# A change to a kernel

A Trainium2 kernel in raw Bass. Each change is traced through the code before it is run; then its result is given, and at the end why.

## The inputs

From the reference program:

~~~python
D_MODEL = 2048
BATCH = 1
SEQ = 256
DEPTH = 1
MLA_HEADS = 8
QK_NOPE = 128
QK_ROPE = 64
V_HEAD = 128
Q_LORA = 512
KV_LORA = 512
ROPE_THETA = 10000.0
SWA_Q_HEADS = 16
SWA_KV_HEADS = 2
SWA_GROUP = SWA_Q_HEADS // SWA_KV_HEADS
SWA_HEAD_DIM = 64
WINDOW = 128
BLOCK = 128
REL_BUCKETS = 32
REL_MAX_DIST = 128
MLP_HIDDEN = 4 * D_MODEL
EPS = 1e-6
MLA_WIDTH = MLA_HEADS * V_HEAD
SWA_WIDTH = SWA_Q_HEADS * SWA_HEAD_DIM
MIX_WIDTH = MLA_WIDTH + SWA_WIDTH
SWA_KV_WIDTH = SWA_KV_HEADS * SWA_HEAD_DIM
IN_WIDTH = Q_LORA + KV_LORA + QK_ROPE + SWA_WIDTH + 2 * SWA_KV_WIDTH
IN_SPLIT_POINTS = (
    Q_LORA,
    Q_LORA + KV_LORA,
    Q_LORA + KV_LORA + QK_ROPE,
    Q_LORA + KV_LORA + QK_ROPE + SWA_WIDTH,
    Q_LORA + KV_LORA + QK_ROPE + SWA_WIDTH + SWA_KV_WIDTH,
)
SGU_WIDTH = D_MODEL // 2
SGU_CHUNK = 128
SGU_GROUPS = 8
SGU_GROUP_DIM = SGU_WIDTH // SGU_GROUPS
HY_WIDTH = D_MODEL // 2
HY_ORDER = 2
HY_SHORT = 3
HY_EMB = 33
HY_BANDS = (HY_EMB - 1) // 2
def setup_inputs(seed=0):
    out = dict(first_inputs(seed))
    for name, value in second_inputs(seed + 1).items():
        if name != "x":
            out[name + "_2"] = value
    return out
def setup_inputs(seed=0):
    import zlib
    import numpy as np
    out = dict(_drawn_inputs(seed))
    spreads = {}
    factors = {'attn_norm': 3.325,
     'q_a_norm': 8.0,
     'kv_a_norm': 6.016,
     'sinks': 8.0,
     'b_ada_2': 8.0,
     'b_in_2': 8.0,
     'sgu_ln_g_2': 192.368,
     'sgu_ln_b_2': 200.0,
     'sgu_b_2': 200.0,
     'hy_conv_w_2': 2.876,
     'hy_conv_b_2': 8.0,
     'hy_w1_2': 7.767,
     'hy_b1_2': 8.0,
     'hy_w2_2': 6.526,
     'hy_b2_2': 8.0,
     'hy_freq_2': 8.0,
     'hy_w3_2': 5.813,
     'hy_skip_2': 2.994,
     'w_branch_b_2': 2.927,
     'b_o_2': 200.0,
     'ln1_b_2': 2.831,
     'b_m1_2': 8.0,
     'b_m2_2': 8.0,
     'ln2_b_2': 2.749,
     'sgu_w_2': 3.071}
    for name, (base, spread) in spreads.items():
        noise = np.random.default_rng([zlib.crc32(name.encode()), seed]).standard_normal(out[name].shape)
        drawn = base * np.exp(spread * noise) if base else spread * noise
        out[name] = __import__('jax').numpy.asarray(drawn.astype(out[name].dtype))
    for name, factor in factors.items():
        out[name] = (out[name] * factor).astype(out[name].dtype)
    return out
~~~

## The kernel

This version passes the check below. Parts that the changes do not touch are left out, as marked.

~~~python
import math
from contextlib import ExitStack
import concourse.bass as bass
import numpy as np
from concourse import mybir
F32 = mybir.dt.float32
F32R = mybir.dt.float32r
I32 = mybir.dt.int32
BF16 = mybir.dt.bfloat16
ALU = mybir.AluOpType
ACT = mybir.ActivationFunctionType
AX = mybir.AxisListType
P = 128
D = 2048
S = 256
NB = S // P
DC = D // P
# ... lines 18 to 21 left out
ROPE = 64
HALF = ROPE // 2
SWH = 16
SWD = 64
NPAIR = SWH // 2
# ... lines 27 to 29 left out
SGUC = 8
# ... lines 31 to 35 left out
TILE = 2048
RING = 5
HIGH = 3
T_IN, T_KR, T_QB, T_KVB, T_WOUT = 0, 18, 19, 22, 26
T_MLP1 = 42
T_Z = 170
T_BA, T_BB, T_WO, T_MLP2 = 242, 250, 258, 274
# ... lines 43 to 56 left out
U_IN, U_QB, U_KVB, U_WOUT, U_MLP1, U_Z = 0, 10, 16, 24, 32, 80
U_BA, U_BB, U_WO, U_MLP2, U_END = 116, 124, 132, 136, 184
QT, QU = 32, 12
UPT, UPU = 16, 8
# ... lines 61 to 63 left out
def stream_order():
    order, a = [("w", w) for w in range(T_MLP1 + 2)], 0
    for step in range(T_MLP1, N_TILES - 2):
        order.append(("w", step + 2))
        if step < T_Z:
            q, l = divmod(step - T_MLP1, QT)
            of = DEALT[q + 1] - DEALT[q]
            due = DEALT[q] + min(of, of * (l + 1) // (28 if q == 3 else 32))
        elif step < T_MLP2:
            due = DEALT[4] + min(80 - DEALT[4], max(0, step - T_BA + 5) // 2)
# ... lines 74 to 80 left out
ORDER = stream_order()
WHERE = {what: n for n, what in enumerate(ORDER)}
def place(w):
    return WHERE["w", w]
def job(w):
# ... lines 86 to 92 stand in the diff
        n, kq = WOUT_ORDER[w - T_WOUT]
        return "tok", U_WOUT + n + (4 if kq >= 2 else 0), 4 * kq
    if T_Z <= w < T_BA:
# ... lines 96 to 102 stand in the diff
        return "tok", U_WO + (w - T_WO) // 4, 4 * ((w - T_WO) % 4)
    t0, u0 = (T_MLP1, U_MLP1) if w < T_Z else (T_MLP2, U_MLP2)
    q, l = divmod(w - t0, QT)
    if w < t0 + 4:
        l = (0, 2, 1, 3)[l]
    if l < UPT:
        return "up", u0 + QU * q + l // 2, 8 * (l % 2)
# ... lines 110 to 130 stand in the diff
    ("attn_norm", 16), ("q_a_norm", 4), ("kv_a_norm", 4), ("mlp_norm", 16), ("final_norm", 16),
    ("b_ada", 96), ("b_in", 72), ("sgu_g", 8), ("sgu_b", 8), ("conv_w", 72), ("conv_b", 24),
    ("skip", 16), ("ln1_g", 16), ("ln1_b", 16), ("b_m1", 64), ("ln2_g", 16),
    ("ln2_b", 16), ("sinks", 16), ("hb1", 1), ("hb2", 1), ("freq", 1), ("inv", 1), ("thr", 1), ("negt", 2),
# ... lines 135 to 145 left out
def _program(nc, dram, out, ctx):
    names = {}
    def sem(name):
        if name not in names:
            names[name] = ctx.enter_context(nc.semaphore(name))
        return names[name]
    A0 = -(-nc.sbuf_base // 64) * 64
    ctx.enter_context(nc.sbuf_tensor("arena", [P, 53200], F32))
    def at(name, shape, dt, off):
        return nc.alloc_sbuf_tensor_at(name, shape, dt, offset=A0 + off)
    K = 1024
    stage = at("stage", [P, RING, TILE], F32, 0)
    w_lo = at("w_lo", [P, RING, TILE], F32R, 0)
    w_hi = at("w_hi", [P, HIGH, TILE], F32R, 40 * K)
# ... lines 160 to 162 left out
    H = 112 * K
    hs = at("hs", [P, DC, 2 * S], F32R, H)
    xin = at("xin", [P, DC, 2 * S], F32R, H)
# ... lines 166 to 191 left out
    F0 = 64 * K
    c_q = at("c_q", [P, LC, 2 * S], F32R, F0)
    c_kv = at("c_kv", [P, LC, 2 * S], F32R, F0 + 8 * K)
    c_raw = at("c_raw", [P, 2 * LC, S], F32, F0 + 16 * K)
# ... lines 196 to 201 stand in the diff
    rep = at("rep", [P, 3, P], F32, Z + 48 * K + 512)
    diag = at("diag", [P, NB, P], F32, F0 + 16 * K)
    bias = at("bias", [P, SWH, 3 * P], F32, Z)
    q_nope = at("q_nope", [P, NH, S], F32, Z)
# ... lines 206 to 208 left out
    q_rope = at("q_rope", [P, 4, S], F32, F0 + 16 * K)
    rope_tmp = at("rope_tmp", [P, 4, S], F32, F0 + 20 * K)
    k_swa = at("k_swa", [P, S], F32, Z + 32 * K)
    v_swa = at("v_swa", [P, S], F32, Z + 33 * K)
# ... lines 213 to 215 left out
    tev = at("tev", [P, 2, 2, S], F32, Z + 50 * K)
    r_x = at("r_x", [P, S], F32, Z + 38 * K)
# ... lines 218 to 221 left out
    prob_b = at("prob_b", [P, 2, 3 * P], F32, F0 + 28 * K)
# ... lines 223 to 226 left out
    ang = at("ang", [P, S], F32, F0 + 24 * K)
    turns = at("turns", [P, S], F32, F0 + 25 * K)
# ... lines 229 to 254 left out
    mixacc = at("mixacc", [P, DC, S], F32, H + 16 * K)
# ... lines 256 to 276 left out
    y_b = at("y_b", [P, SGUC, 2 * S], F32R, X0 + 16 * K)
# ... lines 278 to 281 left out
    cond_kept = nc.dram_tensor("cond_kept", (P, D), F32, kind="Internal").ap()
    gates = nc.dram_tensor("gates", (2, DC, P), F32, kind="Internal").ap()
    parked = nc.dram_tensor("parked", (P, NB, D), F32, kind="Internal").ap()
    spectra = nc.dram_tensor("spectra", (4, P, 4, 512), F32, kind="Internal").ap()
    ps = ctx.enter_context(nc.psum_tensor("ps", [P, 8, 512], F32))
# ... lines 287 to 292 left out
    loaded = [sem(f"weights_loaded_{i}") for i in range(RING)]
    hi_ready, lo_ready = sem("hi_ready"), sem("lo_ready")
    tile_done = sem("tile_done")
    cross_ready, squared, act_hi = sem("cross_ready"), sem("squared"), sem("act_hi")
    psum_free = [sem(f"psum_free_{i}") for i in range(2)]
    evac_done = sem("evac_done")
    ada_mac = sem("ada_mac")
    def since(name, what):
        return {"normed": 4, "scaled": 3, "hi": 5, "lo": 5}.get(what, 4) * ("f", "ln1", "ln2").index(name)
    def acc(u):
        b = 2 * (u % 2)
        return ps[:, b:b + 2, 0:S]
    def summed(e, u, w):
        if T_QB <= w < T_WOUT and u % 2 == 0:
            e.wait_ge(sem("half_done"), w - T_QB + 1)
        else:
            e.wait_ge(tile_done, w + 1)
# ... lines 310 to 317 stand in the diff
        return ps[:, b:b + 2, :].rearrange("p b (h s) -> p (b h) s", h=2)
    def block(n):
        return slice(512 * n, 512 * n + 512)
    blk = ctx.enter_context(nc.Block())
    @blk.sync
    def _(sp):
        ws = dram["wstream"]
        def load(n):
            m = columns_of(ORDER[n][1]) if ORDER[n][0] == "w" else TILE
            sp.dma_start(stage[:, n % RING, 0:m], ws[n][:, 0:m]).then_inc(loaded[n % RING], 16)
# ... lines 328 to 338 left out
        for n in range(RING, len(ORDER)):
            kind, k = ORDER[n - RING]
            if kind == "w":
                sp.wait_ge(tile_done, k + 1)
# ... lines 343 to 351 left out
    def _(pool):
# ... lines 353 to 372 left out
        def load_w3(i):
            n, half = divmod(i, 2)
# ... lines 375 to 386 left out
        pool.wait_ge(tile_done, T_Z)
# ... lines 388 to 419 left out
        pool.wait_ge(evac_done, U_WO)
        pool.dma_start(bm_row[:], dram["bm_row"]).then_inc(sem("bm_loaded"), 16)
        pool.wait_ge(evac_done, U_MLP2)
# ... lines 423 to 431 left out
    def _(pe):
        def weights_moved(w, rhs, k0, nj, u, off, first, last, ready):
            for j in range(nj):
# ... lines 435 to 437 left out
                for c in range(2):
                    a = off + (j * 2 + c) * P
                    o2 = acc(u)[:, c]
                    hi, lo = w_hi[:, w % HIGH, a:a + P], w_lo[:, place(w) % RING, a:a + P]
# ... lines 442 to 445 left out
        def narrow(w, rhs, u):
            for k in range(DC):
                o2 = acc(u)[0:ROPE, 0]
                a = slice(k * ROPE, k * ROPE + ROPE)
                hi, lo = w_hi[:, w % HIGH, a], w_lo[:, place(w) % RING, a]
# ... lines 451 to 454 left out
        def both_halves(w, rhs, k0, nj, u, first, last, ready, hook):
            for j in range(nj):
                k = k0 + j
# ... lines 458 to 463 left out
                hi = [w_hi[:, w % HIGH, (j * 2 + c) * P:(j * 2 + c) * P + P] for c in range(2)]
                lo = [w_lo[:, place(w) % RING, (j * 2 + c) * P:(j * 2 + c) * P + P] for c in range(2)]
                if end:
                    for c in range(2):
                        pe.matmul(out[c][:, S:2 * S], lo[c], rhs[:, k, 0:S], start=False, stop=False)
                for c in range(2):
                    mm = pe.matmul(out[c], hi[c], rhs[:, k, :], start=(first and j == 0), stop=end)
                if not end:
                    for c in range(2):
                        mm = pe.matmul(out[c][:, S:2 * S], lo[c], rhs[:, k, 0:S], start=False, stop=False)
            return mm
        def tokens_apart(w, rhs, k0, u):
            for t in range(NB):
                for j in range(4):
                    k = k0 + j
                    a = j * 512
                    hi, lo = w_hi[:, w % HIGH, a:a + 512], w_lo[:, place(w) % RING, a:a + 512]
                    o2 = ps[:, 2 * (u % 2) + t, :]
                    x_hi, x_lo = rhs[:, k, t * P:t * P + P], rhs[:, k, S + t * P:S + t * P + P]
                    pe.matmul(o2, x_hi, hi, start=False, stop=False)
                    pe.matmul(o2, x_lo, hi, start=False, stop=False)
                    mm = pe.matmul(o2, x_hi, lo, start=False, stop=(j == 3))
# ... lines 486 to 488 left out
        def tokens_moved(w, rhs, k0, u, first, last):
            for j in range(4):
                k = k0 + j
                a = j * 512
                hi, lo = w_hi[:, w % HIGH, a:a + 512], w_lo[:, place(w) % RING, a:a + 512]
                for t in range(NB):
                    o2 = ps[:, 2 * (u % 2) + t, :]
                    x_hi, x_lo = rhs[:, k, t * P:t * P + P], rhs[:, k, S + t * P:S + t * P + P]
                    pe.matmul(o2, x_hi, hi, start=(first and j == 0), stop=False)
# ... lines 498 to 513 stand in the diff
            pe.wait_ge(lo_ready, w + 1)
            if first and u >= 2:
                pe.wait_ge(psum_free[u % 2], u // 2)
            if kind == "pair":
                weights_moved(w, rhs, 0, 4, u, 0, True, True, ready).then_inc(sem("half_done"), 1)
                if hook is not None:
                    hook()
                if u + 1 >= 2:
                    pe.wait_ge(psum_free[(u + 1) % 2], (u + 1) // 2)
                mm = weights_moved(w, rhs, 0, 4, u + 1, 1024, True, True, ready)
            elif kind == "tok":
                if ready is not None:
                    pe.wait_ge(*ready(k0 // 4))
# ... lines 527 to 535 stand in the diff
                    weights_moved(w, rhs, k0, 4, u, 0, first, False, ready)
                    hook()
                    mm = weights_moved(w, rhs, k0 + 4, 4, u, 1024, False, ends(w), ready)
                else:
                    mm = weights_moved(w, rhs, k0, 8, u, 0, first, ends(w), ready)
            mm.then_inc(tile_done, 1)
# ... lines 542 to 573 left out
        def head_scores(h):
            if h >= 2:
                pe.wait_ge(sem("head_scores_taken"), h - 1)
            for c0, qb, n in ((0, 0, P), (P, 1, S)):
                o2 = ps[:, 4 + h % 2, c0:c0 + n]
# ... lines 579 to 605 left out
        def swa_values(b):
            for h in range(2):
                a = slice(64 * h, 64 * h + 64)
                o2 = ps[64 * h:64 * h + 64, 6, :]
                pe.matmul(o2[:, 0:P], vs_tok[:, 0, a], prob_t[:, 3 * h, :], start=True, stop=True)
                pe.matmul(o2[:, P:S], vs_tok[:, 0, a], prob_t[:, 3 * h + 1, :], start=True, stop=False)
                mm = pe.matmul(o2[:, P:S], vs_tok[:, 1, a], prob_t[:, 3 * h + 2, :], start=False, stop=True)
            return mm
        def attend(b):
# ... lines 615 to 619 left out
                swa_scores(b + 1).then_inc(sem("scores_ready"), 1)
            if b < NPAIR:
                pe.wait_ge(sem("probs_ready"), b + 1)
                if b:
# ... lines 624 to 630 stand in the diff
                pe.wait_ge(sem("bias_taken"), 2)
                for t in range(NB):
                    mm = pe.matmul(ps[:, 7, t * P:t * P + P], ones[:], diag[:, t, :], start=True, stop=True)
                mm.then_inc(sem("rx_spread"), 1)
            if w in CHUNK:
# ... lines 636 to 639 left out
                elif ch == 3:
                    pe.wait_ge(sem("rx_taken"), 1)
                elif ch > 1:
                    pe.wait_ge(sem("bias_taken"), ch - 1)
                for k in range(16):
                    o2 = ps[:, 4 + 2 * (ch % 2) + k // 8, (k % 8) * 4 * SWH:(k % 8 + 1) * 4 * SWH]
                    for i in range(3):
                        mm = pe.matmul(o2, steps[:, ch % 2, k, :], rel_part[:, i, :], start=(i == 0), stop=(i == 2))
# ... lines 648 to 650 left out
            if w == SWA_0 - 2:
                pe.wait_ge(evac_done, U_IN + 2)
                pe.wait_ge(sem("bias_taken"), 5)
                swa_scores(0).then_inc(sem("scores_ready"), 1)
            if w == T_KR:
                c_spread(0)
            if w == SWA_0 - 1:
                pe.wait_ge(sem("bias_taken"), 6)
                for j in range(NB):
                    mm = pe.transpose(ps[:, 7, j * P:j * P + P], v_swa[:, j * P:j * P + P], ident[:])
                mm.then_inc(sem("vs_turned"), 1)
            if SWA_0 <= w <= SWA_0 + NPAIR:
# ... lines 663 to 665 left out
                if b + 1 < NPAIR:
                    pe.wait_ge(evac_done, U_IN + 2 + (b + 1) // 2)
                attend(b)
        def first_scores():
            pe.wait_ge(evac_done, U_QB + 10)
            head_scores(0)
        for w in range(T_QB, T_WOUT):
# ... lines 673 to 680 left out
            if w == T_QB:
                c_sums(1)
                pe.wait_ge(evac_done, U_IN + 10)
# ... lines 684 to 690 left out
            if w == T_KVB:
                pe.wait_ge(evac_done, U_QB + 6)
# ... lines 693 to 696 left out
            if w in (MLA_0 - 3, MLA_0 - 2):
                j = w - (MLA_0 - 3)
                pe.wait_ge(evac_done, U_QB + 8 + 2 * j)
# ... lines 700 to 710 left out
        def m_turn(n):
            pe.wait_ge(evac_done, U_MLP1 - 4 + n + 1)
# ... lines 713 to 780 left out
        mlp(T_MLP1, U_MLP1, lambda h: (sem("m_lo"), h // 2 + 1), after=lambda: m_turn(3))
        def turn_normed(name, n):
# ... lines 783 to 786 left out
            if n == 3:
                pe.wait_ge(sem("seam_lo"), since(name, "lo") + 2)
            turn_block(n, TURN[n], (sem("seam_normed"), since(name, "normed")) if n == 0 else None).then_inc(sem("seam_turned"), 1)
        def turn_input(i):
            n, half = divmod(i, 2)
# ... lines 792 to 797 left out
            else:
                pe.wait_ge(evac_done, U_Z + 10 + 2 * half)
# ... lines 800 to 823 left out
        for w in range(T_Z, T_BA):
# ... lines 825 to 827 left out
            tile(w, xs, (lambda h: (sem("seam_lo"), since("f", "lo") + (h + 1 if h < 2 else h // 2 + 2))) if w < T_Z + 4 else None,
# ... lines 829 to 873 left out
        mlp(T_MLP2, U_MLP2, lambda h: (sem("seam_lo"), since("ln1", "lo") + (h + 1 if h < 2 else h // 2 + 2)), hook=lambda: turn_normed("ln1", 3))
        pe.wait_ge(evac_done, U_END)
# ... lines 876 to 882 left out
    def _(act):
        def split(w):
            n = place(w)
            act.wait_ge(loaded[n % RING], 16 * (n // RING + 1))
            if w >= HIGH:
                act.wait_ge(tile_done, w - HIGH + 1)
            m = columns_of(w)
            act.activation(w_hi[:, w % HIGH, 0:m], stage[:, n % RING, 0:m], ACT.Copy).then_inc(hi_ready, 1)
        def square_block(n, u_end, last=False):
            if not last:
                act.wait_ge(evac_done, u_end - 4 + n + 1)
            if n or u_end == U_Z:
                act.wait_ge(sem("block_squared"), n + (0 if u_end == U_MLP1 else 4))
            for t in range(NB):
                if last:
                    act.wait_ge(*((sem("first_half_added"), 1) if t == 0 else (evac_done, u_end)))
# ... lines 899 to 909 left out
        def normed_hi(name, n, sh, sc, w):
            act.wait_ge(sem("seam_turned"), since(name, "turned") + n + 1)
            if n >= 2:
                act.wait_ge(sem("seam_lo"), since(name, "lo") + n)
# ... lines 914 to 919 left out
            if n == 0:
                act.wait_ge(sem("seam_lower"), since(name, "lower") + 1)
                act.activation(xs[:, 0:2, 0:S], turned[:, 0, 0:2], ACT.Copy).then_inc(sem("seam_hi"), 1)
                act.wait_ge(sem("seam_upper"), since(name, "upper") + 1)
                act.activation(xs[:, 2:4, 0:S], turned[:, 0, 2:4], ACT.Copy).then_inc(sem("seam_hi"), 1)
# ... lines 925 to 929 left out
            act.activation(xs[:, 4 * n:4 * n + 4, 0:S], turned[:, n % 2], ACT.Copy).then_inc(sem("seam_hi"), 1)
        def scale_block(name, n):
            for t in range(NB):
                a = resid[:, t, block(n)]
                if name == "f":
                    ins = act.activation(a, a, ACT.Copy, scale=r_tok[:, t:t + 1])
# ... lines 936 to 946 left out
        act.activation(warm[:], ones[:, 0:2], ACT.Copy)
        split(0)
        act.wait_ge(sem("cols_loaded"), 16)
        for g in range(4):
            act.wait_ge(sem(f"x_loaded_{g}"), 16)
            for i in range(4 * g, 4 * g + 4):
                act.activation(xin[:, i, 0:S], xraw[:, i, S:2 * S], ACT.Copy, scale=col("attn_norm", i)).then_inc(
# ... lines 954 to 964 left out
        def take_turned(b):
            act.wait_ge(sem("probs_turned"), b + 1)
            if b:
                act.wait_ge(sem("values_ready"), b)
            act.activation(prob_t[:, 0:4], ps[:, 6, :].rearrange("p (a b) -> p a b", b=P), ACT.Copy).then_inc(
# ... lines 970 to 975 stand in the diff
                act.wait_ge(sem("c_summed"), 1)
            act.activation(sqf[:], c_raw[:, 4 * i:4 * i + 4, :], ACT.Square).then_inc(sem("c_squared"), 1)
            for c in range(LC):
                act.activation((c_q, c_kv)[i][:, c, 0:S], c_raw[:, 4 * i + c, :], ACT.Copy,
                               scale=col(("q_a_norm", "kv_a_norm")[i], c)).then_inc(sem("c_hi"), 1)
        def swa_out(b):
            act.wait_ge(sem("values_ready"), b + 1)
            act.activation(q_swa[:, b, :], ps[:, 6, 0:S], ACT.Copy).then_inc(sem("attn_out"), 1)
        for w in range(T_IN, T_QB):
            b = w - SWA_0
            if 1 <= b <= NPAIR:
                take_turned(b - 1)
            if w != 1:
                split(w + 2)
            if 0 < b < NPAIR:
                softmax_exp(b)
                act.activation(st[:, 22:26], st[:, 18:22], ACT.Exp).then_inc(sem("sink_exp"), 1)
            if w == T_KR - 1:
                act.activation(warm[:], ones[:, 0:2], ACT.Sqrt)
                token_root()
            if 1 <= b <= NPAIR:
                swa_out(b - 1)
            if w == 0:
                split(3)
                act.wait_ge(sem("tokens_loaded"), 16 * NB)
                for t in range(NB):
                    act.activation(aside[:, t], resid[:, t, :], ACT.Square, accum_out=sums[:, t, 0:1]).then_inc(
                        sem("x_squared"), 1)
            if w == 2:
                token_root()
            if w == SWA_0 - 1:
                softmax_exp(0)
                act.activation(st[:, 22:26], st[:, 18:22], ACT.Exp).then_inc(sem("sink_exp"), 1)
                act.wait_ge(sem("vs_turned"), 1)
                act.activation(vs_tok[:], ps[:, 7, 0:S].rearrange("p (a b) -> p a b", b=P), ACT.Copy).then_inc(
                    sem("vs_taken"), 1)
            if w == T_KR - 4:
# ... lines 1013 to 1018 stand in the diff
        for w in range(T_QB, T_WOUT):
            split(w + 2)
            if w == T_QB:
# ... lines 1022 to 1025 left out
            if w == T_QB + 2:
                act.wait_ge(tile_done, T_QB)
                act.wait_ge(sem("attn_out"), NPAIR)
                act.activation(xin[:, 0:NH, 0:S], q_swa[:], ACT.Copy).then_inc(sem("swa_hi"), 1)
            if w == T_QB + 1:
                act.wait_ge(sem("rope_spread"), 1)
                act.activation(k_rope[:], ps[:, 7, :].rearrange("p (c s) -> p c s", c=2), ACT.Copy).then_inc(
# ... lines 1033 to 1036 left out
            if w in (MLA_0 - 3, MLA_0 - 2):
                j = w - (MLA_0 - 3)
                act.wait_ge(sem("v_turned"), j + 1)
                act.activation(v_tok[:, :, 4 * j * P:4 * (j + 1) * P], ps[:, 6:8, :], ACT.Copy).then_inc(
# ... lines 1041 to 1047 left out
        def head_take_turned(h):
            act.wait_ge(sem("head_turned"), h + 1)
            i = 3 * (h % 2)
            act.activation(prob_t[:, i:i + 3], ps[:, 6, 0:3 * P].rearrange("p (a b) -> p a b", b=P),
                           ACT.Copy).then_inc(sem("head_probs_t"), 1)
        def head_hi(h):
            act.wait_ge(sem("head_valued"), h + 1)
            act.activation(xin[:, NH + h, 0:S], ps[:, 7, 0:S], ACT.Copy).then_inc(sem("head_hi"), 1)
        def m_hi(n):
            act.wait_ge(sem("m_turned"), n + 1)
            src = turned_bank(4 + 2 * (n % 2))
            for i in range(4):
                ins = act.activation(xs[:, 4 * n + i, 0:S], src[:, i, :], ACT.Copy, scale=col("mlp_norm", 4 * n + i))
# ... lines 1061 to 1078 left out
        def take_up(u, w):
            i = up_count(u)
            b = 2 * (u % 2)
            act.wait_ge(tile_done, w + 1)
            act.wait_ge(evac_done, u if i % UPU == 0 else u - 1)
            if i == 0:
                act.wait_ge(sem("block_squared"), 4)
            act.activation(tev[:, u % 2], ps[:, b:b + 2, S:2 * S], ACT.Copy).then_inc(cross_ready, 1)
            j = i % UPU
            act.wait_ge(squared, i + 1)
            act.activation(hs[:, 2 * j:2 * j + 2, 0:S], tev[:, u % 2], ACT.Copy).then_inc(act_hi, 1)
        for w in range(T_MLP1, T_Z):
# ... lines 1091 to 1099 left out
            if a == 21:
# ... lines 1101 to 1103 left out
                act.activation(hid_k[:], hid[:], ACT.Copy).then_inc(sem("hid_hi"), 1)
            for i in range(4):
                if w == filter_tile(i) - 4:
                    act.wait_ge(sem("w3_loaded"), 64 * (i + 1))
                    act.activation(w3_hi[:], w3[:], ACT.Copy).then_inc(sem("w3_high"), 1)
# ... lines 1109 to 1113 left out
            for i in range(4):
                if w == filter_tile(i) + 6:
# ... lines 1116 to 1118 left out
                    act.activation(k_made[:, 1:4:2], ps[:, 5:8:2, :], ACT.Copy).then_inc(sem("odd_taken"), 1)
            kind, u, _ = job(w)
# ... lines 1121 to 1129 left out
        def take_z(u):
            i = u - U_Z
            if i < 4:
                dst, fn = z_v[:, 2 * i:2 * i + 2, :], ACT.Gelu
            elif i < 8:
                dst, fn = z_u[:, 2 * i - 8:2 * i - 6, :], ACT.Gelu
            elif i < 28:
                dst, fn = gate_b[:, 2 * i - 40:2 * i - 38, :], ACT.Sigmoid
            else:
                dst, fn = mixacc[:, 2 * i - 56:2 * i - 54, :], ACT.Sigmoid
# ... lines 1140 to 1144 left out
            ins.then_inc(evac_done, 1)
# ... lines 1146 to 1152 left out
        def take_input(i):
# ... lines 1154 to 1158 left out
            act.activation(u_tok[:], ps[:, 6:8, :], ACT.Copy).then_inc(sem("u_ready"), 1)
        def take_odd(i):
# ... lines 1161 to 1165 left out
            act.activation(v_spec[:, 1:4:2], ps[:, 5:8:2, :], ACT.Copy).then_inc(sem("odd_taken"), 1)
        act.wait_ge(sem("spectrum_stored"), 64)
        for w in range(T_Z, T_BA):
            split(w + 2)
            kind, u, _ = job(w)
# ... lines 1171 to 1186 left out
            if ends(w):
                summed(act, u, w)
                b = 2 * (u % 2)
                act.wait_ge(evac_done, u - 1)
                if 8 <= i < 20:
                    for c in range(2):
                        ins = act.activation(tev[:, u % 2, c], ps[:, b + c, S:2 * S], ACT.Identity,
                                             bias=col("b_in", 2 * i + c))
                    ins.then_inc(cross_ready, 1)
                else:
                    act.activation(tev[:, u % 2], ps[:, b:b + 2, S:2 * S], ACT.Copy).then_inc(cross_ready, 1)
            if w == T_Z + 15:
                root()
            if w == T_Z + 17:
                act.wait_ge(sem("v_centered"), 2)
                for g in range(SGUC):
# ... lines 1203 to 1205 left out
            if w in (T_Z + 19, T_Z + 21):
                j = (w - T_Z - 19) // 2
                act.wait_ge(sem("vn_turned"), j + 1)
                act.activation(vn_tok[:, j].rearrange("p (a b) -> p a b", a=2), ps[:, 6:8, :], ACT.Copy).then_inc(
                    sem("vn_taken"), 1)
            if w == T_Z + 29:
                act.wait_ge(sem("gated"), 1)
                act.activation(y_a[:, :, 0:S], z_v[:], ACT.Copy).then_inc(sem("ya_hi"), 1)
        def take_yb(half):
            act.wait_ge(sem("conv_out"), 3 + half)
            act.wait_ge(tile_done, T_BA)
            act.activation(y_b[:, 4 * half:4 * half + 4, 0:S], z_h[:, 4 * half:4 * half + 4, :],
                           ACT.Copy).then_inc(sem("yb_hi"), 1)
        def take_gate(i):
# ... lines 1220 to 1222 left out
            act.activation(gate_t[:], ps[0:DC, 6, 0:P], ACT.Copy).then_inc(sem("gate_taken"), 1)
        for w in range(T_BA, T_BB):
            split(w + 2)
            if w == T_BA + 2:
                take_gate(0)
            if w == T_BA:
# ... lines 1229 to 1234 stand in the diff
            act.activation(mixs[:, c:c + 2, 0:S], tev[:, u % 2], ACT.Copy).then_inc(sem("mix_hi"), 1)
        for w in range(T_BB, T_WO):
            split(w + 2)
            if w > T_BB:
                mix_hi(U_BB + w - T_BB - 1)
# ... lines 1240 to 1246 left out
        for w in range(T_MLP2, N_TILES):
            if w + 2 < N_TILES:
                split(w + 2)
            kind, u, _ = job(w)
            if kind == "up" and ends(w):
# ... lines 1252 to 1271 left out
    def _(dve):
# ... lines 1273 to 1277 left out
        tt, ts, stt = dve.tensor_tensor, dve.tensor_scalar, dve.scalar_tensor_tensor
        def split(w):
# ... lines 1280 to 1282 left out
            tt(w_lo[:, slot, 0:m], stage[:, slot, 0:m], f(w_hi[:, w % HIGH, 0:m]), ALU.subtract).then_inc(lo_ready, 1)
# ... lines 1284 to 1301 left out
        def over(r, n):
            return r[:].unsqueeze(1).broadcast_to([P, n, S])
        def took(ins, u):
            ins.then_inc(psum_free[u % 2], 1)
            dve.wait_ge(psum_free[u % 2], u // 2 + 1)
        def took_done(ins, u):
            took(ins, u)
            dve.nop().then_inc(evac_done, 1)
        split(0)
        dve.wait_ge(sem("cols_loaded"), 16)
        for i in range(DC):
# ... lines 1313 to 1317 left out
            if i % 4 == 3:
                ins.then_inc(sem("xin_ready"), 1)
            if i == 7:
                split(1)
        def turn_back(dst, src, n, shift, signal):
# ... lines 1323 to 1328 left out
            ts(dst, dst, -3.1415925, None, ALU.max).then_inc(signal, 1)
# ... lines 1330 to 1355 left out
        def latent(i):
            for c in range(LC):
                dve.wait_ge(sem("c_hi"), LC * i + c + 1)
                dst = (c_q, c_kv)[i]
# ... lines 1360 to 1380 left out
        def chunk_steps(ch):
            part, half = divmod(ch, 2)
            qb, kb = ((0, 0), (1, 0), (1, 1))[part]
            pq = pos_f[:, qb * P:qb * P + P].unsqueeze(1).broadcast_to([P, 16, P])
            a = (kb * 2 + half) * 16
# ... lines 1386 to 1398 left out
        for w in range(T_IN, T_QB):
# ... lines 1400 to 1407 left out
            if w == 2:
                dve.wait_ge(sem("x_squared"), NB)
                token_rsqrt(sums[:, :, 0], D, EPS)
                tt(diag[:], ident[:].unsqueeze(1).broadcast_to([P, NB, P]),
                   r_tok[:].unsqueeze(2).broadcast_to([P, NB, P]), ALU.mult).then_inc(sem("rx_diag"), 1)
            if w == 3:
# ... lines 1414 to 1433 stand in the diff
                take_bias(CHUNK[w])
            if w == SWA_0 - 2:
                link(ts(ang[:], pos_f[:], col("inv"), None, ALU.mult))
            if w == SWA_0 - 1:
# ... lines 1438 to 1442 left out
            if w == T_KR - 4:
                latent(0)
            if w == T_KR - 3:
                fold_latent(0)
            if w == T_KR - 1:
# ... lines 1448 to 1461 left out
        for w in range(T_QB, T_WOUT):
# ... lines 1463 to 1466 left out
            _, u0, _ = job(w)
            for u in range(u0, u0 + 2):
                summed(dve, u, w)
                t = acc(u)
                i = u - U_QB
                if i < 4:
                    dst = q_nope[:, 2 * i:2 * i + 2, :]
                elif i < 6:
                    dst = q_rope[:, 2 * i - 8:2 * i - 6, :]
                elif i < 10:
                    dst = v_feat[:, 2 * i - 12:2 * i - 10, :]
                else:
                    dst = k_nope[:, 2 * i - 20:2 * i - 18, :]
# ... lines 1480 to 1488 left out
            if w == T_KVB + 2:
                dve.wait_ge(sem("swa_hi"), 1)
                tt(xin[:, 0:NH, S:2 * S], q_swa[:], f(xin[:, 0:NH, 0:S]), ALU.subtract).then_inc(sem("swa_split"), 1)
# ... lines 1492 to 1506 left out
        def head_lo(h):
            dve.wait_ge(sem("head_hi"), h + 1)
            tt(xin[:, NH + h, S:2 * S], ps[:, 7, 0:S], f(xin[:, NH + h, 0:S]), ALU.subtract).then_inc(
# ... lines 1510 to 1541 left out
        def condition(w):
            n = place(w) + 1
            kind, a = ORDER[n] if n < len(ORDER) else ("w", 0)
            if kind == "a":
                dve.wait_ge(loaded[n % RING], 16 * (n // RING + 1))
                src = stage[:, n % RING, :]
                stt(src, src, 1.0, cond[:], ALU.mult, ALU.mult, accum_out=mod[:, a:a + 1]).then_inc(ada_mac, 1)
        def take_up(u, second):
# ... lines 1550 to 1552 left out
            dve.wait_ge(cross_ready, cross_count(u) + 1)
# ... lines 1554 to 1564 left out
        for w in range(T_MLP1, T_Z):
# ... lines 1566 to 1610 left out
            kind, u, _ = job(w)
# ... lines 1612 to 1615 left out
            else:
# ... lines 1617 to 1619 left out
                for t in range(NB):
                    if w in LAST:
                        dve.wait_ge(*((sem("half_done"), 8) if t == 0 else (tile_done, w + 1)))
# ... lines 1623 to 1637 left out
        def normed_lo(name, n):
            if n == 0:
                for i in range(2):
                    dve.wait_ge(sem("seam_hi"), since(name, "hi") + i + 1)
# ... lines 1642 to 1645 left out
            dve.wait_ge(sem("seam_hi"), since(name, "hi") + n + 2)
# ... lines 1647 to 1691 left out
        def skip_add(i):
            n, half = divmod(i, 2)
# ... lines 1694 to 1701 left out
        def gate(i):
            n, half = divmod(i, 2)
            dve.wait_ge(evac_done, U_Z + 14 + 4 * n + 2 * half)
# ... lines 1705 to 1724 left out
        def side_taps(u):
            dve.wait_ge(sem("middle_done"), u - U_Z - 7)
# ... lines 1727 to 1732 left out
            ins.then_inc(evac_done, 1)
        for w in range(T_Z, T_BA):
# ... lines 1735 to 1738 left out
            if ends(w):
                i = u - U_Z
                t = tev[:, u % 2]
                dve.wait_ge(cross_ready, cross_count(u) + 1)
                took(tt(t, acc(u), t, ALU.add), u)
            conv_work(w - T_Z)
            if w == T_Z + 9:
                dve.wait_ge(evac_done, U_Z + 4)
# ... lines 1747 to 1750 left out
            if w == T_Z + 11:
                dve.wait_ge(sem("v_summed"), 1)
                link(ts(va[:], ps[:, 4, 0:S], 1.0 / 1024, None, ALU.mult))
                tt(z_v[:], z_v[:], over(va, SGUC), ALU.subtract).then_inc(sem("v_centered"), 1)
# ... lines 1755 to 1757 left out
            if w == T_Z + 16:
                tt(z_v[:], z_v[:], over(vb, SGUC), ALU.mult).then_inc(sem("v_centered"), 1)
            if w == T_Z + 25:
                dve.wait_ge(sem("mixed"), 1)
                dve.wait_ge(evac_done, U_Z + 8)
                tt(z_v[:].rearrange("p g (j k) -> p g j k", j=2),
                   ps[:, 4:8, :].rearrange("p b (h j k) -> p (b h) j k", h=2, j=2),
                   sgb[:].unsqueeze(2).broadcast_to([P, SGUC, 2, P]), ALU.add).then_inc(sem("mixed_taken"), 1)
# ... lines 1766 to 1771 left out
            if w == T_BA - 4:
                dve.wait_ge(sem("cond_moved"), 32)
            if w >= T_BA - 4:
# ... lines 1775 to 1782 left out
        def yb_lo(half):
            dve.wait_ge(sem("yb_hi"), half + 1)
            tt(y_b[:, 4 * half:4 * half + 4, S:2 * S], z_h[:, 4 * half:4 * half + 4, :],
               f(y_b[:, 4 * half:4 * half + 4, 0:S]), ALU.subtract).then_inc(sem("yb_split"), 1)
        for w in range(T_BA, T_BB):
            split(w + 2)
            condition(w + 2)
            l = w - T_BA
# ... lines 1791 to 1799 stand in the diff
        def mix_lo(u):
            c = 2 * (u - U_BB)
            dve.wait_ge(sem("mix_hi"), u - U_BB + 1)
            tt(mixs[:, c:c + 2, S:2 * S], tev[:, u % 2], f(mixs[:, c:c + 2, 0:S]), ALU.subtract).then_inc(evac_done, 1)
        for w in range(T_BB, T_WO):
            split(w + 2)
            condition(w + 2)
            u = U_BB + w - T_BB
            if w > T_BB + 1:
                mix_lo(u - 2)
            summed(dve, u, w)
            t = tev[:, u % 2]
            dve.wait_ge(evac_done, u - 1)
            c = 2 * (u - U_BB)
            took(tt(t, acc(u), gate_b[:, c:c + 2, :], ALU.mult), u)
            tt(t, t, mixacc[:, c:c + 2, :], ALU.add).then_inc(sem("mix_ready"), 1)
        def moment(t, n):
            return dve.bn_stats(moments[:, t, n, :], resid[:, t, block(n)])
        def last_block(u, row, i):
            for t in range(NB):
                if t == 0:
                    dve.wait_ge(sem("half_done"), 7 + i)
                else:
                    dve.wait_ge(tile_done, LAST[i - 1] + 1)
# ... lines 1824 to 1826 left out
                else:
                    took(ins, u)
# ... lines 1829 to 1834 left out
                else:
                    ins.then_inc(evac_done, 1)
        def means():
            token_rsqrt(mean_var[:, :, 1], 1, LN_EPS)
        for w in range(T_WO, T_MLP2):
# ... lines 1840 to 1847 left out
            _, u, k0 = job(w)
# ... lines 1849 to 1865 left out
            elif ends(w):
# ... lines 1867 to 1874 left out
                moment(1, n).then_inc(evac_done, 1)
        dve.wait_ge(evac_done, U_MLP2)
# ... lines 1877 to 1879 left out
        for w in range(T_MLP2, N_TILES):
# ... lines 1881 to 1884 left out
            kind, u, _ = job(w)
# ... lines 1886 to 1908 left out
            else:
# ... lines 1910 to 1917 left out
                for t in range(NB):
                    o2 = ps[:, 2 * (u % 2) + t, :]
# ... lines 1920 to 1933 left out
                moment(1, n).then_inc(evac_done, 1)
        dve.wait_ge(evac_done, U_END)
# ... lines 1936 to 1962 left out
def lay_out(a):
# ... lines 1964 to 1966 left out
    pair = np.arange(SWH).reshape(2, NPAIR).T.reshape(-1)
# ... lines 1968 to 1978 left out
    def mlp(up, down):
        up, down = up[0], down[0]
# ... lines 1981 to 1993 left out
    at = np.array([place(i) for i in range(N_TILES)])
# ... lines 1995 to 2029 left out
    before = np.where(k > q, 0.0, MASKED).astype(f32)
# ... lines 2031 to 2074 left out
~~~

## The check

Each version is built for the chip and then run in the instruction-level simulator with its race detector on. The run must end, and the outputs must be finite and agree with the reference within bounds. A version can fail by a data race, a semaphore race, a deadlock, NaN or inf, wrong values, a read of memory that it has not written, or a refusal by the build. The simulator fills memory that was never written with NaN and refuses most reads of bytes that still belong to an earlier tile.

## Change 1, to the kernel above

~~~diff
--- before.py
+++ after.py
@@ -86,7 +86,7 @@
     if w == T_KR:
         return "narrow", U_IN + 9, 0
     if w < T_QB:
-        return "feat", U_IN + w // 2, 8 * (w % 2)
+        return "cross", U_IN + w // 2, 8 * (w % 2)
     if w < T_WOUT:
         return "pair", U_QB + 2 * (w - T_QB), 0
     if w < T_MLP1:
@@ -96,7 +96,7 @@
         l = (0, 2, 1, 3)[w - T_Z] if w < T_Z + 4 else w - T_Z
         return "cross", U_Z + l // 2, 8 * (l % 2)
     if T_BA <= w < T_BB:
-        return "column", U_BA + w - T_BA, 0
+        return "whole", U_BA + w - T_BA, 0
     if T_BB <= w < T_WO:
         return "half", U_BA + w - T_BA, 0
     if T_WO <= w < T_MLP2:
@@ -110,21 +110,24 @@
     return "tok", u0 + QU * q + UPU + (l - UPT) // 4, 4 * (l % 4)
 def begins(w):
     kind, u, k0 = job(w)
-    return kind in ("column", "half", "pair", "narrow") or k0 == 0 or T_WOUT <= w < T_MLP1 and k0 == 8
+    return kind in ("whole", "half", "pair", "narrow") or k0 == 0 or T_WOUT <= w < T_MLP1 and k0 == 8
 def ends(w):
     kind, u, k0 = job(w)
     if T_WOUT <= w < T_MLP1:
         return k0 in (4, 12)
-    return kind in ("column", "half", "pair", "narrow") or k0 == (12 if kind == "tok" else 8)
+    return kind in ("whole", "half", "pair", "narrow") or k0 == (12 if kind == "tok" else 8)
 def columns_of(w):
     return TILE // 2 if w == T_KR else TILE
 def up_count(u):
     q, j = divmod(u - (U_MLP1 if u < U_Z else U_MLP2), QU)
     return UPU * (q if u < U_Z else 4 + q) + j
+N_CROSS_IN = U_QB - 1 - U_IN
 def cross_count(u):
-    if U_Z <= u < U_BA:
-        return 4 * UPU + u - U_Z
-    return up_count(u) + (U_BA - U_Z if u >= U_BA else 0)
+    if u < U_QB:
+        return u - U_IN
+    if U_Z <= u < U_BB:
+        return N_CROSS_IN + 4 * UPU + u - U_Z
+    return N_CROSS_IN + up_count(u) + (U_BB - U_Z if u >= U_BB else 0)
 COLS = {}
 NCOL = 0
 for _name, _n in (
@@ -196,6 +199,7 @@
     steps = at("steps", [P, 2, 16, P], BF16, F0 + 24 * K)
     v_tok = at("v_tok", [P, NB, NH * P], F32, F0 + 24 * K)
     sqf = at("sqf", [P, 4, S], F32, Z + 50 * K)
+    in_cross = at("in_cross", [P, 2, 2, S], F32, F0 + 8 * K)
     c_diag = at("c_diag", [P, NB, P], F32, F0 + 26 * K)
     aside = at("aside", [P, 2, D], F32, F0)
     kr_raw = at("kr_raw", [ROPE, S], F32, F0 + 16 * K)
@@ -310,8 +314,6 @@
     TURN = (4, 6, 2, 4)
     def filter_tile(i):
         return T_MLP1 + 24 + 11 * i
-    def one_bank(u):
-        return ps[:, 2 * (u % 2), :].rearrange("p (c s) -> p c s", c=2)
     def conv_bank(c):
         return ps[:, 4 + c // 2, (c % 2) * S:(c % 2) * S + S]
     def turned_bank(b):
@@ -498,16 +500,6 @@
                     pe.matmul(o2, x_lo, hi, start=False, stop=False)
                     mm = pe.matmul(o2, x_hi, lo, start=False, stop=(last and j == 3))
             return mm
-        def column_by_column(w, rhs, u):
-            for c in range(2):
-                for k in range(SGUC):
-                    a = (k * 2 + c) * P
-                    o2 = one_bank(u)[:, c]
-                    hi, lo = w_hi[:, w % HIGH, a:a + P], w_lo[:, place(w) % RING, a:a + P]
-                    pe.matmul(o2, hi, rhs[:, k, 0:S], start=(k == 0), stop=False)
-                    pe.matmul(o2, hi, rhs[:, k, S:2 * S], start=False, stop=False)
-                    mm = pe.matmul(o2, lo, rhs[:, k, 0:S], start=False, stop=(k == SGUC - 1))
-            return mm
         def tile(w, rhs, ready=None, hook=None):
             kind, u, k0 = job(w)
             first = begins(w)
@@ -527,9 +519,7 @@
                 mm = tokens_apart(w, rhs, k0, u) if w in LAST else tokens_moved(w, rhs, k0, u, first, ends(w))
             elif kind == "narrow":
                 mm = narrow(w, rhs, u)
-            elif kind == "column":
-                mm = column_by_column(w, rhs, u)
-            elif kind in ("up", "cross"):
+            elif kind in ("up", "cross", "whole"):
                 mm = both_halves(w, rhs, k0, 8, u, first, ends(w), ready, hook)
             else:
                 if hook is not None:
@@ -624,7 +614,7 @@
                     pe.wait_ge(sem("attn_out"), b)
                 turn_probs(b).then_inc(sem("probs_turned"), 1)
         for w in range(T_IN, T_QB):
-            tile(w, xin, (lambda g: (sem("xin_ready"), g + 1)) if w < T_IN + 2 else None)
+            tile(w, xin, (lambda g: (sem("xin_ready"), g // 2 + 1)) if w < T_IN + 2 else None)
             if w == 3:
                 pe.wait_ge(sem("ones_ready"), 1)
                 pe.wait_ge(sem("rx_diag"), 1)
@@ -970,6 +960,12 @@
                 sem("probs_t_ready"), 1)
             act.activation(prob_t[:, 4:6], ps[:, 7, 0:2 * P].rearrange("p (a b) -> p a b", b=P), ACT.Copy).then_inc(
                 sem("probs_t_ready"), 1)
+        def take_cross(u, w, dst):
+            b = 2 * (u % 2)
+            act.wait_ge(tile_done, w + 1)
+            if u >= 2:
+                act.wait_ge(evac_done, u - 1)
+            act.activation(dst[:, u % 2], ps[:, b:b + 2, S:2 * S], ACT.Copy).then_inc(cross_ready, 1)
         def latent(i):
             act.wait_ge(evac_done, U_IN + 7 + 2 * i)
             if i:
@@ -1013,6 +1009,10 @@
                 latent(0)
             if w == T_KR:
                 latent(1)
+            if w < T_KR and ends(w):
+                if w == 1:
+                    act.wait_ge(sem("x_squared"), NB)
+                take_cross(job(w)[1], w, in_cross)
         def c_row_out(i):
             act.wait_ge(sem("c_rows"), i + 1)
             act.activation((r_q, r_kv)[i][:], ps[:, 4 + i, 0:S], ACT.Copy).then_inc(sem("c_taken"), 1)
@@ -1229,6 +1229,7 @@
                 take_z(U_BA - 1)
             if w in (T_BA + 2, T_BA + 4):
                 take_yb((w - T_BA) // 2 - 1)
+            take_cross(job(w)[1], w, tev)
         def mix_hi(u):
             act.wait_ge(sem("mix_ready"), u - U_BB + 1)
             c = 2 * (u - U_BB)
@@ -1414,20 +1415,24 @@
                 dve.wait_ge(sem("rx_spread"), 1)
                 link(dve.tensor_copy(r_x[:], ps[:, 7, 0:S]))
                 dve.nop().then_inc(sem("rx_taken"), 1)
-                summed(dve, U_IN, 1)
-                t = acc(U_IN)
+                dve.wait_ge(cross_ready, 1)
+                t = in_cross[:, 0]
+                took(tt(t, acc(U_IN), t, ALU.add), U_IN)
                 tt(k_swa[:], t[:, 0, :], r_x[:], ALU.mult)
-                took_done(tt(v_swa[:], t[:, 1, :], r_x[:], ALU.mult), U_IN)
+                tt(v_swa[:], t[:, 1, :], r_x[:], ALU.mult).then_inc(evac_done, 1)
             _, u, _ = job(w)
             if ends(w) and w > 1:
-                summed(dve, u, w)
-                t = acc(u)
                 i = u - U_IN
                 if i == 9:
+                    summed(dve, u, w)
+                    t = acc(u)
                     took_done(tt(kr_raw[:], t[0:ROPE, 0, :], r_x[0:ROPE, :], ALU.mult), u)
                 else:
                     dst = q_swa[:, 2 * i - 2:2 * i, :] if i < 5 else c_raw[:, 2 * i - 10:2 * i - 8, :]
-                    took_done(tt(dst, t, over(r_x, 2), ALU.mult), u)
+                    t = in_cross[:, u % 2]
+                    dve.wait_ge(cross_ready, cross_count(u) + 1)
+                    took(tt(t, acc(u), t, ALU.add), u)
+                    tt(dst, t, over(r_x, 2), ALU.mult).then_inc(evac_done, 1)
             if w and w + 1 in CHUNK:
                 chunk_steps(CHUNK[w + 1])
             if w in CHUNK:
@@ -1791,9 +1796,11 @@
             u = U_BA + l
             if l == 0:
                 dve.wait_ge(evac_done, U_BA)
-            summed(dve, u, w)
+            dve.wait_ge(cross_ready, cross_count(u) + 1)
+            t = tev[:, u % 2]
             c = 2 * l
-            took_done(tt(mixacc[:, c:c + 2, :], mixacc[:, c:c + 2, :], one_bank(u), ALU.mult), u)
+            took(tt(t, acc(u), t, ALU.add), u)
+            tt(mixacc[:, c:c + 2, :], mixacc[:, c:c + 2, :], t, ALU.mult).then_inc(evac_done, 1)
             conv_work(w - T_Z)
             if l in (3, 5):
                 yb_lo(l // 2 - 1)
~~~

### Trace

1. The hunks, in order.
- `job`: input tiles 0..17 turn from "feat" to "cross"; tiles T_BA..T_BB-1 turn from "column" to "whole".
- `begins`/`ends`: the name "whole" replaces "column".
- `cross_count`: N_CROSS_IN = 10-1-0 = 9; the counts for `cross_ready` are re-based.
- `in_cross`: [P,2,2,256] F32 at F0+8K, 4 KiB.
- `one_bank` and `column_by_column` go; "whole" goes to `both_halves`.
- `xin_ready` argument: g+1 becomes g//2+1.
- ACT: new `take_cross`, called in the input loop and in the T_BA loop.
- DVE: input evacuation and T_BA evacuation add the cross half in place, then multiply.

2. Do the weight offsets still match? `feat` used `a = off + (j * 2 + c) * P`, with j 0..7. `both_halves` uses `(j * 2 + c) * P`. The removed routine used `(k * 2 + c) * P` for k 0..7. All are equal, so the layout of the stream need not move. Output is `out[c]` of 512 fp32, one 2 KiB bank each; the later sum of columns 0:S and S:2S gives hi·x_hi plus hi·x_lo plus lo·x_hi, the same three products as before.

3. A "whole" tile is both first and last. The hi matmul at j=0 carries `start=(first and j == 0)`, over the whole 512 columns, and lo follows with start=False. At the end step lo goes first, then hi with stop. The definition of `end` is left out, but it is evaluated inside the j loop. For j=7 the bits are already set, so both orders add. The Trainium skill's PSUM page says a first matmul clears the bank's bits and later ones add where the bit is set. That fits.

4. Does g//2+1 wait for enough of `xin`? The T_Z tiles through the same routine use `h + 1 if h < 2 else h // 2 + 2`, against blocks where chunks 0:2 and 2:4 come separately and then four at a time. That makes h = k//2. `xin_ready` rises once per four chunks, so chunk k needs k//4+1 = h//2+1: k=0 needs 1, k=5 (h=2) needs 2, k=15 (h=7) needs 4. Correct.

5. Counts of `cross_ready`. Input: ends at w=1,3,..,17, nine increments, counts 0..8. T_MLP1: 32 increments, 9..40. Z: 36 units from 41 to 76. BA: 8 units, 77..84. T_MLP2: `up_count` starts at 32, plus 9, plus U_BB-U_Z = 44, gives 85. The waits use count+1. All match, and ACT alone increments.

6. Bytes of `in_cross`: F0+8K to F0+12K. Known aliases: `aside` (F0 to F0+16K) and `c_kv` (F0+8K to F0+16K). ACT squares into `aside` at w=0; at w=1 it waits `x_squared` for NB=2 before `take_cross`, which closes the first overlap. `c_kv` is written in `latent(1)` at w=18 after `evac_done` >= 9. The ninth increment is on unit 8's multiply, the last reader of `in_cross`. `c_q` stays below F0+8K. The alias with `c_kv` is closed. Other tensors in the left-out allocation lines cannot be checked.

7. Slot reuse. Unit 2 writes slot 0 only after `evac_done` >= 1, set by the v_swa multiply of unit 0. The k_swa multiply precedes it on the DVE queue, and that queue is strict FIFO. Unit 8 waits for 7, which covers unit 6. The add's result is read by the multiply after `took` has waited on its own `psum_free`, so the same-engine read after write is guarded, as the Trainium skill's VectorE page asks.

8. PSUM. ACT reads columns 256:512 of banks 2(u%2), +1; DVE reads columns 0:256 of the same banks. DVE waits `cross_ready` count+1 first, so the engines never meet in a bank. PE rewrites after `psum_free`, which is attached to the add. Unit 9, narrow, keeps the old path and waits for unit 7's free. The counts remain one per unit.

9. Lost waits: the old `took_done` made DVE wait for the final write; the new multiply only increments `evac_done`. Readers of `c_raw` on DVE come after `c_hi`, which ACT raises after `evac_done`. PE readers of q_swa wait `evac_done`. In BB, `dve.wait_ge(evac_done, u - 1)` covers mixacc of the matching earlier unit.

10. T_BA. Unit U_BA: ACT has run `take_z(U_BA - 1)`, then `take_cross` waits `evac_done` >= U_BA-1, so slot 0 of `tev` is free. DVE at l=0 waits `evac_done` U_BA, then `cross_ready` 78. Last unit U_BB-1: slot 1; BB's unit U_BB+1 waits `evac_done` U_BB before reusing it. No overlap. Operands are one PSUM and one SBUF input, or two SBUF inputs at partition 0; all legal.

11. Can the new ACT-to-DVE dependence close a cycle? Early trips: DVE at w=3 waits `rx_spread`, from PE after tile 3; it needs `cross_ready` 1, issued by ACT at w=1 after tile_done 2. Unit 1 needs ACT at w=3. ACT's token_root at w=2 depends on DVE's w=2 work, which precedes any cross wait. These close.

12. A sharper place is w = SWA_0-1. ACT waits `vs_turned` before its `take_cross`; PE raises that after `bias_taken` 6; DVE's `take_bias(CHUNK[w])` follows its evacuation in a trip. If the sixth chunk sits in that very trip and w is odd, there is a ring. If w is even, no tile ends and none exists. SWA_0 and CHUNK are left out. `if w and w + 1 in CHUNK` and the rx order put chunks 0 and 1 at w=1 and 2; a consecutive run ends at w=6, an even trip, which would be free of the ring. Not proven either way.

13. A like place: `take_yb` at T_BA+2 waits `conv_out` 3 before `take_cross` of that trip, while DVE's `conv_work` follows its cross wait. It hangs only if that gate runs at l=2 or later; the schedule is left out. `take_yb(1)` at T_BA+4 has the same shape.

14. Weighing: layouts, counts, slots, banks and the known aliases all close on printed lines. The riskiest new access is `in_cross` over `aside` and `c_kv`, closed by the `x_squared` wait and by `latent(1)`'s wait for `evac_done` 9. The remaining risk is a hang through ACT's position in steps 12 and 13, which no printed line shows to occur. The forecast is a pass.

Verdict before the run: it passes the check (chance of passing: 69 in 100).

### Result

The version deadlocked.

~~~text
DeadlockException: Deadlock detected!
simulate(): machine quiescent with 18 timeline(s) still parked — deadlock:
  Core 0: DVE waits for ACT, ACT waits for DVE.
  Core 0: DVE is stuck at I-17456 (TensorTensor, kernel.py:1434): cross_ready (Sem108) is 8 and must be >= 9. ACT I-15054 (Activation, kernel.py:968) would add 1, but comes 3 instructions after I-15049, where ACT is stuck; 108 more instructions would add to it.
  Core 0: ACT is stuck at I-15049 (Activation, kernel.py:899): token_var_ready (Sem218) is 1 and must be >= 2. DVE I-17462 (EventSemaphore, just before kernel.py:1299) would add 1, but comes 3 instructions after I-17456, where DVE is stuck; 4 more instructions would add to it.
  Core 0: PE 
~~~

## Trying a fix

DVE waits for `cross_ready` 9 and sees 8: unit 8, w=17, which is T_KR - 1. ACT, in `token_root()` of that trip, sees `token_var_ready` at 1 and needs 2; DVE's signal comes after its add. The ninth `cross_ready` comes from `take_cross`, which the change put at the trip's end, behind `token_root()`. Step 11 checked only w=2. The message's PE line is cut. The repair must issue unit 8's copy before the root; DVE's add must stay ahead of the multiply that frees the slot. Step 13's place has the same shape: `take_yb` waits for `conv_out` ahead of `take_cross`, while `conv_work` follows DVE's cross wait. Its schedule is left out, so a ring there is only likely. Taking it after `take_cross` at T_BA+3 and T_BA+5 meets `yb_lo` at l=3 and 5.

~~~diff
--- before.py
+++ after.py
@@ -988,4 +988,5 @@
                 act.activation(st[:, 22:26], st[:, 18:22], ACT.Exp).then_inc(sem("sink_exp"), 1)
             if w == T_KR - 1:
+                take_cross(job(w)[1], w, in_cross)
                 act.activation(warm[:], ones[:, 0:2], ACT.Sqrt)
                 token_root()
@@ -1010,5 +1011,5 @@
             if w == T_KR:
                 latent(1)
-            if w < T_KR and ends(w):
+            if w < T_KR - 1 and ends(w):
                 if w == 1:
                     act.wait_ge(sem("x_squared"), NB)
@@ -1228,7 +1229,7 @@
             if w == T_BA:
                 take_z(U_BA - 1)
-            if w in (T_BA + 2, T_BA + 4):
+            take_cross(job(w)[1], w, tev)
+            if w in (T_BA + 3, T_BA + 5):
                 take_yb((w - T_BA) // 2 - 1)
-            take_cross(job(w)[1], w, tev)
         def mix_hi(u):
             act.wait_ge(sem("mix_ready"), u - U_BB + 1)
~~~

At w=17 `take_cross` needs only tile 17 and `evac_done` 7, both independent of the root, so DVE reaches its `token_var_ready` signal. Nine input increments remain. In the T_BA loop, DVE's conv work up to l=3 and l=5 can now precede the matching `take_yb`, whose `(w - T_BA) // 2 - 1` still gives 0 and 1. Left are later unprinted waits, such as `take_gate`, and aliases of `in_cross` among left-out tensors. A pass is more likely than not. Chance of passing: 75 in 100.

The patched version passed the check.

The pass confirms that calling `take_cross` before `token_root()` cures the ring; it was not run on a chip. "Step 11 checked only w=2" is too strong: it also took units 0 and 1. "must issue" is unproven, since DVE's block body is left out. The `take_yb` hunk guessed at a left-out schedule: no run tested it alone, and it gives up the earlier y_b copies by an added order.

## Why change 1 failed

The message and the code decide the case: two in-order streams each wait for an increment that stands behind the other's wait. Before the change DVE's evacuation waited through `summed`, on PE's `tile_done`, and needed nothing that ACT issues behind `token_root()`. A chip would likely hang too (not run): the Trainium skill's page on debugging hangs lists an unsatisfiable set of semaphore waits as a cause.

The trace in hindsight. Step 11 went wrong. It asked whether the new dependence closes a cycle, took up `token_root` at w = 2, and never visited the other call, printed under ACT's `if w == T_KR - 1:`. At w = 2 no tile ends. At w = 17 one does, so the argument does not carry over.

ACT's call at w = 2 answers DVE's `token_rsqrt` at w = 2. DVE also has a block for `T_KR - 1`, whose place after the evacuation shows in the listing. Its body is left out, but pairing and position made this the likeliest ring.

Step 12 described the right shape at `SWA_0 - 1` but settled nothing. The patched version keeps that order and passes, so it does not hang there. This pass does not settle step 13's order, because the patched version moved `take_yb`. Step 14 called the remaining risk one that "no printed line shows to occur", without a list of the ACT waits ahead of the added call. The recounted `cross_ready` totals 9, 41, 77 and 85 hold.

To carry over. When an evacuation on one engine gains a wait for another engine, list every wait that stands before each new increment on the engine that makes it, those of trips where no tile ends included. Check that none needs, directly or through a third engine, work that stands behind the new wait for that increment. Clearing one call of a helper does not clear its other calls.
